# A change to a kernel

A Trainium2 kernel in raw Bass. Each change is traced through the code before it is run; then its result is given, and at the end why.

## The inputs

From the reference program:

~~~python
D_MODEL = 2048
BATCH = 1
SEQ = 256
DEPTH = 1
PLE_DIM = 256
D_MIX = D_MODEL
MLSTM_HEADS = 4
MLSTM_HEAD_DIM = (D_MIX // 2) // MLSTM_HEADS
MLSTM_WIDTH = MLSTM_HEADS * MLSTM_HEAD_DIM
MLSTM_CHUNK = 64
FOX_HEADS = 8
FOX_HEAD_DIM = (D_MIX - MLSTM_WIDTH) // FOX_HEADS
FOX_WIDTH = FOX_HEADS * FOX_HEAD_DIM
FOX_BLOCK = 128
D_FF = ((8 * D_MODEL // 3 + 255) // 256) * 256
CONV_WIDTH = 3
EPS = 1e-6
IN_SIZES = (MLSTM_WIDTH, MLSTM_WIDTH, MLSTM_WIDTH, MLSTM_WIDTH, MLSTM_HEADS, MLSTM_HEADS,
            FOX_WIDTH, FOX_WIDTH, FOX_WIDTH, FOX_HEADS)
IN_TOTAL = sum(IN_SIZES)
D_MIX_2 = D_MODEL
CONV_W = D_MIX_2 // 2
CONV_GROUPS = 16
GLA_HEADS = 4
GLA_DV = D_MIX_2 - CONV_W
HEAD_V = GLA_DV // GLA_HEADS
GLA_DK = GLA_DV // 2
HEAD_K = GLA_DK // GLA_HEADS
GATE_RANK = 16
GATE_TAU = 16
CHUNK = 64
CONV_K = 3
D_FF_2 = 5632
D_IN = 3 * CONV_W + 2 * GLA_DK + 2 * GLA_DV + GATE_RANK
_drawn_inputs = setup_inputs
def setup_inputs(seed=0):
    out = dict(first_inputs(seed))
    for name, value in second_inputs(seed + 1).items():
        if name != "x":
            out[name + "_2"] = value
    return out
def setup_inputs(seed=0):
    import zlib
    import numpy as np
    out = dict(_drawn_inputs(seed))
    spreads = {}
    factors = {'mlstm_out_g': 7.127,
     'fox_q_g': 8.0,
     'fox_k_g': 8.0,
     'ffn_norm_g': 3.949,
     'conv_b': 5.588,
     'ple_norm_g': 200.0,
     'b_mod_2': 4.752,
     'mix_pre_w_2': 12.787,
     'mix_post_w_2': 42.672,
     'gate_w2_2': 3.214,
     'gate_b_2': 200.0,
     'gla_norm_w_2': 200.0,
     'ffn_pre_w_2': 19.517,
     'ffn_post_w_2': 43.632}
    for name, (base, spread) in spreads.items():
        noise = np.random.default_rng([zlib.crc32(name.encode()), seed]).standard_normal(out[name].shape)
        drawn = base * np.exp(spread * noise) if base else spread * noise
        out[name] = __import__('jax').numpy.asarray(drawn.astype(out[name].dtype))
    for name, factor in factors.items():
        out[name] = (out[name] * factor).astype(out[name].dtype)
    return out
~~~

## The kernel

This version passes the check below. Parts that the changes do not touch are left out, as marked.

~~~python
from concourse import bass, mybir
F32 = mybir.dt.float32
F32R = mybir.dt.float32r
I32 = mybir.dt.int32
ALU = mybir.AluOpType
ACT = mybir.ActivationFunctionType
AX_X = mybir.AxisListType.X
P = 128
T = 256
D = 2048
KC = D // P
EPS = 1e-6
STRIP = 512
NB = STRIP // P
GK = 2
# ... lines 16 to 24 left out
MOD_HALVES = D // MOD_IN
# ... lines 26 to 28 left out
NORM_CHUNKS = (2, 2, 4, 4, 4)
# ... lines 30 to 43 left out
class Layer:
# ... lines 45 to 51 left out
        self.g0, self.n0, self.h0 = Layer.count_g, Layer.count_n, Layer.count_h
# ... lines 53 to 73 left out
    def mod_tiles(self, i, s, j):
        if self.mod is None:
            return ()
        if not self.unrolled:
            half = self.per_pair // 2
# ... lines 79 to 92 left out
    def end(self):
# ... lines 94 to 115 left out
class Steps:
    def __init__(self, eng, sem):
        self.eng, self.sem, self.n, self.i, self.per = eng, sem, 0, None, 0
    def mark(self, ins):
        ins.then_inc(self.sem, 1)
        self.n += 1
    def wait(self):
        self.eng.wait_ge(self.sem, self.n if self.i is None else self.i * self.per + (self.n - self.first * self.per))
    def do(self, ins):
        self.mark(ins)
        self.wait()
# ... lines 127 to 135 left out
def for_pairs(eng, layer, body, steps=None, per=0, peel=False):
# ... lines 137 to 148 left out
def two_block_kernel(nc, a, out):
    layers = plan_layers()
# ... lines 151 to 189 left out
    def sb(name, shape, dt=F32, over=None, skip=0):
        size = 4
        for n in shape[1:]:
            size *= n
        if over is None:
            offset = at[0]
            at[0] += -(-size // 32) * 32
        else:
            offset = place[over] + skip
        place[name] = offset
        return nc.alloc_sbuf_tensor_at(name, shape, dt, offset=offset)
# ... lines 201 to 205 left out
    xr = sb("xr", [P, 2, D])
# ... lines 207 to 215 left out
    mod_part = sb("mod_part", [P, MOD_HALVES, 6 * KC])
    mod_w = sb("mod_w", [P, MOD_RING, MOD_IN])
    c_row = sb("c_row", [P, D])
    conv_tmp = sb("conv_tmp", [P, NB, T], over="mod_w")
    ident = sb("ident", [P, P])
    ones = sb("ones", [P, P])
    causal = sb("causal", [P, P])
    causalT = sb("causalT", [P, P])
    up1_rstd = sb("up1_rstd", [P, T], over="causal")
    half = sb("half", [P, NB, T])
    act_out = sb("act_out", [P, NB, T])
# ... lines 227 to 233 stand in the diff
        return mix[:, :, :].rearrange("p b t -> p (b t)")[:, blk * T:blk * T + n]
    xn = mixcols(40, 2 * D).rearrange("p (t d) -> p t d", t=2)
    shifted = mix[:, 0:16, :]
    sig = mixcols(16, 2 * D).rearrange("p (t d) -> p t d", t=2)
    z1 = mixcols(16, 2 * D).rearrange("p (t d) -> p t d", t=2)
    p_rows = mixcols(12, 512).rearrange("p (t d) -> p t d", t=2)
    in1_diag = mixcols(56, T).rearrange("p (t n) -> p t n", t=2)
# ... lines 241 to 247 stand in the diff
        return stat[:, m, 0:8].rearrange("p (t k) -> p t k", k=4)[:, :, k0:k1]
    def mean_part(m):
        return stat[:, m, 8:10]
    def deviation(m, t=None):
        return stat[:, m, 10:12] if t is None else stat[:, m, 10 + t:11 + t]
    def rstd_of(m, t=None):
        return stat[:, m, 12:14] if t is None else stat[:, m, 12 + t:13 + t]
    def strip_cols(k):
        return slice(k * STRIP, (k + 1) * STRIP)
    OUTER = [(t, slice(h * (D // 2), (h + 1) * (D // 2))) for t in range(2) for h in range(2)]
    OUTER_LAST = OUTER[0:2] + [(1, strip_cols(k)) for k in range(4)]
# ... lines 259 to 272 left out
    evac_done = sem("evac_done")
    mod_full = [sem(f"mod_full{i}") for i in range(MOD_RING)]
    mod_used = sem("mod_used")
    names = """gain_loaded par_loaded c_loaded gate_loaded gate2_loaded p_loaded gw2_loaded consts cleared pad2_zeroed masks_made
        x_turned cact_made row_sq y_sq var_made std_made hn_hi x_ready
        diag_made rstd_spread rstd_copied xn_made xn_turned row_half gate_rstd gate_vec_made gate_vec_stored gain_row_loaded gain_row_0_loaded
        gate_hi gate_lo gate_ps gate_half gate_sum gate_ln gates_ready y_hi
        m_scores m_arg m_masked m_exp m_weighed m_num m_floor m_h m_sq m_ss m_var m_std m_og m_y
        f_sq f_var f_std f_scaled f_cols f_queries f_normed cols_turned cols_made
# ... lines 282 to 288 stand in the diff
    FOX_SQUARES = {(0, 3): ((0, 0, 0), (0, 0, 1)), (0, 4): ((0, 1, 0), (0, 1, 1)),
                   (2, 7): ((1, 0, 0),), (3, 0): ((1, 0, 1),), (3, 1): ((1, 1, 0),), (3, 4): ((1, 1, 1),)}
    FOX_NORM = {1: 0, 4: 1}
    FOX_PAIR = {2: 0, 3: 1, 5: 2, 6: 3}
    MLSTM = {7: 0, 8: 1, 10: 2, 11: 3}
    MLSTM_NORM = {8: 0, 9: 1, 11: 2}
    GLA_DECAY = {2: 0, 4: 1, 6: 2, 8: 3}
# ... lines 296 to 325 left out
    g_sq, g_sd, g_one = mix[:, 76:78, :], mix[:, 78, :], mix[:, 84, :]
    g_cum = mix[:, 72:76, :]
    g_log = mix[:, 76:80, :]
    g_qk = mix[:, 60:68, :]
# ... lines 330 to 343 left out
    shift_m, scale_m, gate_m, shift_f, scale_f, gate_f = (modT[:, k * KC:(k + 1) * KC] for k in range(6))
# ... lines 345 to 347 left out
    with block as block:
# ... lines 349 to 354 left out
            def stream(name):
                layer = layers[name]
                def pair(i):
                    for s in range(2):
                        for j in range(layer.G):
                            slot = layer.slot_int(i, s, j) if layer.unrolled else layer.slot(s, j)
                            if name == "in1a" and s == 0 and j in (0, 2, RING):
                                for k in {0: (0,), 2: (1,), RING: (2, 3)}[j]:
                                    load_x(k)
                            sp.wait_ge(lo_made, layer.group(i, s, j) + 1)
                            sp.dma_start(w_raw[:, slot, :, :], source[name](i, s, j)).then_inc(w_full[slot], 16)
                for_pairs(sp, layer, pair)
# ... lines 367 to 374 left out
        def _(pool):
# ... lines 376 to 397 left out
            pool.dma_start(c_row[:, :], a["c_2"].broadcast_to([P, D])).then_inc(S["c_loaded"], 16)
# ... lines 399 to 406 left out
            pool.wait_ge(evac_done, 2 + layers["down1"].end)
            pool.dma_start(g_raw2, a["gates_2"]).then_inc(S["gate2_loaded"], 16)
            pool.dma_start(gate_w2, a["gate_w2_2"][0]).then_inc(S["gw2_loaded"], 16)
            pool.wait_ge(evac_done, 2 + layers["in2"].n0 + 1)
# ... lines 411 to 423 left out
            pool.wait_ge(evac_done, 2 + layers["up2"].end)
# ... lines 425 to 427 left out
        def _(act):
            steps = Steps(act, S["act_step"])
            tally = Tally()
            def wait(name, by=1):
                act.wait_ge(S[name], tally.next(name, by))
            def split_hi(layer, i, s, j):
# ... lines 434 to 442 left out
                nc.scalar.activation(w_hi[:, slot, :, :], w_raw[:, slot, :, :], ACT.Copy).then_inc(hi_made, 1)
            def copy_half(layer, i, s):
# ... lines 445 to 448 left out
                nc.scalar.activation(half[:, :, :], PS[:, st:st + NB, T:2 * T], ACT.Copy).then_inc(half_made, 1)
            def stream(name, piece=None, side=None, evac=None, opening=None):
                layer = layers[name]
                def pair(i, first=False):
                    for s in range(2):
                        for j in range(layer.G):
                            if layer.lead > 1 and layer.last_strip(i, s):
                                if j == layer.G - layer.lead:
                                    evac(layer, i, s, 0)
                                if j == layer.G - 1:
                                    evac(layer, i, s, 1)
                            elif j == layer.G - 1:
                                if not layer.in_rows(i, s):
                                    copy_half(layer, i, s)
                                elif evac:
                                    evac(layer, i, s, None)
                            if not (layer.late and layer.from_end(i, s, j) == 1):
                                split_hi(layer, i, s, j)
                            if opening and s == 0 and (first or layer.unrolled and i == 0):
                                opening(j)
                            if piece and (s or not first):
                                piece(layer, i if s else i - 1, 1 - s, j)
                            if side:
                                side(2 * i + s, j)
                for_pairs(act, layer, pair, peel=piece is not None)
            def all_out(name):
                act.wait_ge(evac_done, 2 + layers[name].end)
            def row_squares(m, k, out=square_out):
                for t in range(2):
                    ins = nc.scalar.activation(out[:, t, :], xr[:, t, strip_cols(k)], ACT.Square, accum_out=part(m, t, k))
                ins.then_inc(S["row_sq"], 1)
            def half_squares(m, t, k, src, made, out=square_out):
                nc.scalar.activation(out[:, t, :], src, ACT.Square, accum_out=part(m, t, k)).then_inc(S[made], 1)
            def post_squares(m, half):
                def evac(layer, i, s, half_strip):
                    k = 2 * i + s
                    bank = 4 * ((layer.n0 + s) % 2)
                    for t in range(2) if half_strip is None else (half_strip,):
                        if half_strip == 0:
                            act.wait_ge(S["row_half"], half)
                        else:
                            act.wait_ge(w_used, layer.group(i, s, layer.G - 1) + 1 + RING)
                        half_squares(m, t, k, PS[:, bank + t, :], "y_sq")
# ... lines 492 to 501 stand in the diff
            def preload(func):
                steps.wait()
                steps.mark(nc.scalar.activation(table_of[:, :], ones[:, 0:1], func))
            def squares_beside(name, m):
                def side(n, j):
                    if n and j == 2:
                        act.wait_ge(evac_done, layers[name].n0 + n + 2)
                        row_squares(m, n - 1)
                return side
            def std(m, t=None):
                wait("var_made")
                nc.scalar.activation(deviation(m, t), deviation(m, t), ACT.Sqrt).then_inc(S["std_made"], 1)
            def norm_hi(name, gain, shift, q):
                c0, n = sum(NORM_CHUNKS[:q]), NORM_CHUNKS[q]
                wait("xn_turned")
                turned = norm_turned(name, q)
                for b in range(n):
                    c = c0 + b
                    to = xs[:, c, 0:T] if q < NORM_WHOLE else shifted[:, c, :]
                    ins = nc.scalar.activation(to, turned[:, b, :], ACT.Identity, scale=gain[:, c:c + 1], bias=shift[:, c:c + 1])
                if q >= NORM_WHOLE:
# ... lines 523 to 531 stand in the diff
                    if j < 2:
                        norm_hi(name, gain, shift, 3 + j)
                return opening
            def scaled_hi(src, gain, k, at=int):
                for b in range(NB):
                    c = NB * k + b
                    ins = nc.scalar.activation(xs[:, at(c), 0:T], src[:, b, :], ACT.Copy, scale=par[:, PCOL[gain] + c:PCOL[gain] + c + 1])
                ins.then_inc(S["hn_hi"], 1)
            def gate_hi(raw, n):
                for k in range(4):
                    nc.scalar.activation(g_hi[:, 4 * k:4 * k + 4, 0:n], raw[:, 4 * k:4 * k + 4, :], ACT.Copy)\
                        .then_inc(S["gate_hi"], 1)
            def gate_half(ps, n):
                wait("gate_ps")
                nc.scalar.activation(act_out[0:n, 0, :], PS[0:n, ps + 3, T:2 * T], ACT.Copy).then_inc(S["gate_half"], 1)
# ... lines 547 to 553 left out
            for k in range(2):
                x_hi(k)
                for slot in (2 * k, 2 * k + 1):
                    act.wait_ge(w_full[slot], 16)
                    act.wait_ge(w_used, slot + 1)
                    nc.scalar.activation(w_hi[:, slot, :, :], w_raw[:, slot, :, :], ACT.Copy).then_inc(hi_made, 1)
            def in1_norm(n, j):
                if (n, j) in ((0, 0), (0, 2)):
                    x_hi(2 + j // 2)
                if (n, j) in ((0, 1), (0, 3)):
# ... lines 564 to 567 left out
                    ins.then_inc(S["row_sq"], 1)
# ... lines 569 to 586 left out
            def split_upper(c, blk, x=xs):
                nc.scalar.activation(x[:, c:c + 4, 0:T], mix[:, blk:blk + 4, :], ACT.Copy).then_inc(S["y_hi"], 1)
# ... lines 589 to 605 left out
            def mixers1(n, j):
# ... lines 607 to 616 left out
                if n in FOX_NORM and j == 2:
                    q0 = 32 + NB * FOX_NORM[n]
                    wait("f_cols")
                    nc.scalar.activation(mix[:, q0:q0 + NB, :], turned_in(ps, 2), ACT.Copy).then_inc(S["f_queries"], 1)
                if n in FOX_PAIR:
# ... lines 622 to 626 left out
                    if j == 5:
                        for e in range(2):
                            wait("f_turned")
                            nc.scalar.activation(fox_lT(h + e), PS[:, ps + e, 0:3 * P], ACT.Copy).then_inc(S["f_copied"], 1)
# ... lines 631 to 634 left out
                if n in MLSTM:
# ... lines 636 to 648 left out
                    if j == 6:
                        wait("m_h")
                        nc.scalar.activation(m_sq, mix[:, 2 * h:2 * h + 2, :], ACT.Square).then_inc(S["m_sq"], 1)
                for f, e, t in FOX_SQUARES.get((n, j), ()):
                    act.wait_ge(evac_done, 2 + layers["in1b"].n0 + 3 * f + e - 1)
                    for b in range(NB):
                        c = 2 * NB * t + NB * e + b
                        ins = nc.scalar.activation(fox_sq[:, c * P:(c + 1) * P], fox_rows(e, f, t, b), ACT.Square,
                                                   accum_out=fox_ss[:, c:c + 1])
# ... lines 658 to 697 left out
            def hidden(func, at, base):
                def piece(layer, i, s, j):
# ... lines 700 to 702 left out
                    if s == 1 and j == at:
                        act.wait_ge(S["h2_made"], i + (base + 1))
                        nc.scalar.activation(hs[:, bass.ds(i * NB, NB), 0:T], half[:, :, :], ACT.Copy).then_inc(S["h2_hi"], 1)
                return piece
            def down_side(up, piece):
                def side(n, j):
# ... lines 709 to 725 left out
            def gate_out(first):
                def evac(layer, i, s, _):
# ... lines 728 to 747 left out
            def store_gain(name, n, k):
                wait("gain_turned")
                nc.scalar.activation(gain_turned[:, :], PS[0:KC, spare(name, n) + 2, 0:P], ACT.Copy).then_inc(S["gain_copied"], 1)
                wait("gain_copied")
                act.dma_start(gate_rows[k].rearrange("(c p) -> c p", p=P), gain_turned[:, :]).then_inc(S["gate_vec_stored"], 16)
            def load_gain(name, n, k):
                act.wait_ge(S["gate_vec_stored"], 16 * (k + 1))
                act.wait_ge(evac_done, 2 + layers[name].n0 + n)
                act.dma_start(gain_row, gate_rows[k:k + 1, strip_cols(n)].broadcast_to([P, STRIP])).then_inc(S["gain_row_loaded"], 16)
# ... lines 757 to 778 left out
            def mixers2(n, j):
# ... lines 780 to 782 left out
                if (n, j) == (1, 4):
                    wait("g_pre", GH)
# ... lines 785 to 787 left out
                if (n, j) == (1, 6):
                    nc.scalar.activation(g_log, g_log, ACT.Ln, bias=1.0).then_inc(S["g_ln"], 1)
                if n in GLA_DECAY and j == gla_first(n) + 2:
                    wait("g_arg")
                    nc.scalar.activation(g_qk, g_qk, ACT.Exp, scale=1.0 / GATE_TAU).then_inc(S["g_decay"], 1)
                if n in GLA_NORM and j == 3:
                    wait("g_var")
                    nc.scalar.activation(g_sd, g_sd, ACT.Sqrt).then_inc(S["g_std"], 1)
                if n in GLA_HEAD and j == 5:
                    h = GLA_HEAD[n]
                    wait("g_out")
                    nc.scalar.activation(g_sq.rearrange("p b t -> p (b t)"), PS[:, ps + 1, :], ACT.Square).then_inc(S["g_sq"], 1)
                    nc.scalar.activation(mixcols(48 + 2 * h, 2 * T), PS[:, ps + 1, :], ACT.Copy).then_inc(S["g_o"], 1)
                if n == 11 and j in (1, 2):
                    wait("c_y")
                    split_upper(0, NB * (j - 1), cf[j - 1])
                if (n, j) == (11, 3):
                    act.wait_ge(evac_done, layers["in2"].n0 + n + 2)
                    nc.scalar.activation(mix[:, 40:44, :], mix[:, 40:44, :], ACT.Silu).then_inc(S["r_silu"], 1)
                if (n, j) == (11, 4):
                    store_gain("in2", 11, 0)
            stream("in2", side=mixers2, opening=in2_opening)
            act.wait_ge(w_used, RING + layers["in2"].end_g)
            wait("g_y")
            split_upper(8, 48)
            all_out("in2")
            nc.scalar.activation(mix[:, 44:48, :], mix[:, 44:48, :], ACT.Silu).then_inc(S["r_silu"], 1)
            wait("g_y")
            split_upper(12, 52)
            def out2_side(n, j):
                if j == 2:
# ... lines 819 to 831 stand in the diff
            def down2_beside(n, j):
                down2_side(n, j)
                if (n, j) == (1, 13):
                    store_gain("down2", 1, 1)
                if n and j == layers["down2"].G - 8:
                    load_gain("down2", n, 1)
                if (n, j) == (1, layers["down2"].G - 7):
                    act.dma_start(gain_row_0, gate_rows[1:2, strip_cols(0)].broadcast_to([P, STRIP])).then_inc(S["gain_row_0_loaded"], 16)
                if (n, j) == (1, 1):
                    preload(ACT.Sqrt)
            stream("down2", side=down2_beside, evac=post_squares(POSTF, 3))
        @block.vector
        def _(dve):
# ... lines 845 to 847 left out
            def wait(name, by=1):
                dve.wait_ge(S[name], tally.next(name, by))
            def mod_tile(layer, i, m):
# ... lines 851 to 853 left out
                V.scalar_tensor_tensor(w, w, 1.0, c, ALU.mult, ALU.mult,
                                       accum_out=mod_part[:, m % MOD_HALVES, bass.ds(block, 1)]).then_inc(mod_used, 1)
# ... lines 856 to 869 left out
            def stream(name, evac, per=0, piece=None, side=None, opening=None, early=None):
                layer = layers[name]
                def pair(i, first=False):
                    for s in range(2):
                        for j in range(layer.G):
                            ps = PS[:, 4 * ((layer.n0 + s) % 2):4 * ((layer.n0 + s) % 2) + NB, :]
                            if layer.lead > 1 and layer.last_strip(i, s):
                                if j == layer.G - layer.lead:
                                    evac(layer, i, s, ps, 0)
                                if j == layer.G - 1:
                                    evac(layer, i, s, ps, 1)
                            elif j == layer.G - 1 and evac:
                                if not layer.in_rows(i, s):
                                    dve.wait_ge(half_made, layer.halved(i, s))
                                evac(layer, i, s, ps, None)
                            if not (layer.late and layer.from_end(i, s, j) <= 2):
                                split_lo(layer, i, s, j)
                            if opening and s == 0 and (first or layer.unrolled and i == 0):
                                opening(j)
                            if early:
                                early(2 * i + s, j)
                            for m in layer.mod_tiles(i, s, j):
                                mod_tile(layer, i, m)
                            if piece and (s or not first):
                                piece(layer, i if s else i - 1, 1 - s, j)
                            if side:
                                side(2 * i + s, j)
                for_pairs(dve, layer, pair, steps, per, peel=piece is not None)
# ... lines 898 to 901 left out
            def strip_used(layer, i, s):
                dve.wait_ge(w_used, layer.group(i, s, layer.G - 1) + 1 + RING)
            def every_block(row):
                return row.rearrange("p (b t) -> p b t", b=1).broadcast_to([P, NB, T])
            def to_listed(strips, rstd=None):
                def evac(layer, i, s, ps, _):
# ... lines 908 to 917 left out
                    elif rstd is None:
                        V.tensor_tensor(mix[:, blk:blk + NB, :], ps[:, :, 0:T], half[:, :, :], ALU.add).then_inc(evac_done, 1)
# ... lines 920 to 924 left out
            def to_rows(layer, i, s, ps, _):
                x = xr[:, :, strip_cols(2 * i + s)]
                strip_used(layer, i, s)
                V.tensor_tensor(x, x, ps[:, 0:2, :], ALU.add).then_inc(evac_done, 1)
            def early_mean(m):
                steps.do(V.tensor_reduce(mean_part(m), parts(m, 0, 3), AX_X, ALU.add))
                steps.do(V.tensor_scalar(mean_part(m), mean_part(m), 1.0 / D, EPS, ALU.mult, ALU.add))
            def last_mean(m, t=None):
                if t is None:
                    last, mean = parts(m, 3, 4)[:, :, 0], mean_part(m)
                else:
                    last, mean = part(m, t, 3), stat[:, m, 8 + t:9 + t]
                V.scalar_tensor_tensor(deviation(m, t), last, 1.0 / D, mean, ALU.mult, ALU.add).then_inc(S["var_made"], 1)
            def whole_mean(m, n):
                steps.do(V.tensor_reduce(mean_part(m), parts(m, 0, n), AX_X, ALU.add))
                V.tensor_scalar(deviation(m), mean_part(m), 1.0 / D, EPS, ALU.mult, ALU.add).then_inc(S["var_made"], 1)
# ... lines 941 to 948 stand in the diff
                    ins.then_inc(S["xn_made"], 1)
                def lo(q):
                    c0, n = sum(NORM_CHUNKS[:q]), NORM_CHUNKS[q]
                    turned = norm_turned(name, q)
                    wait("hn_hi")
                    if q >= NORM_WHOLE:
                        V.tensor_tensor(xs[:, c0:c0 + n, T:2 * T], shifted[:, c0:c0 + n, :], xs[:, c0:c0 + n, 0:T].bitcast(F32),
                                        ALU.subtract).then_inc(S["x_ready"], 1)
                        return
                    for b in range(n):
                        ins = V.tensor_scalar(shifted[:, c0 + b, :], xs[:, c0 + b, 0:T].bitcast(F32), shift[:, c0 + b:c0 + b + 1], None,
                                              ALU.subtract)
                    steps.do(ins)
                    for b in range(n):
                        c = c0 + b
# ... lines 964 to 970 stand in the diff
                scale(3)
                lo(1)
                late_lo(after, 2)
                scale(4)
                lo(2)
                late_lo(after, 1)
                def opening(j):
                    if j < 2:
                        lo(3 + j)
                return opening
# ... lines 981 to 1009 left out
            def in1_norm(n, j):
                if (n, j) in ((0, 0), (0, 2)):
                    scaled_lo(x_turned(2 + j // 2), "mix_norm_g", 2 + j // 2)
                if (n, j) == (0, 3):
                    wait("row_sq", 2)
# ... lines 1015 to 1024 left out
                if (n, j) == (1, 3):
# ... lines 1026 to 1031 left out
                    V.tensor_scalar(g, g, par[0:GATES, N_PAR:N_PAR + 1], None, ALU.add).then_inc(S["gate_sum"], 1)
# ... lines 1033 to 1071 left out
            def mlstm_var(ps):
                wait("m_ss")
                V.tensor_scalar(m_sd, PS[:, ps + 3, 0:T], 1.0 / MD, EPS, ALU.mult, ALU.add).then_inc(S["m_var"], 1)
# ... lines 1075 to 1085 left out
            def mixers1(n, j):
                ps = spare("in1b", n)
                if n in FOX_SUMS and j == 5:
                    wait("f_sq", 4)
                    V.tensor_scalar(fox_rstd, fox_ss, 1.0 / FD, EPS, ALU.mult, ALU.add).then_inc(S["f_var"], 1)
# ... lines 1091 to 1215 left out
            def down_side(up, piece):
                def side(n, j):
# ... lines 1218 to 1243 left out
            def to_embed(first):
                def evac(layer, i, s, ps, _):
# ... lines 1246 to 1300 left out
            def gla_merge(h, l, ps):
                bank, c0 = gla_place(l)
                if l == 0:
                    V.tensor_copy(g_sc[:, P:2 * P], PS[:, ps, 0:P]).then_inc(S["g_merged"], 1)
                    return
                mask = masks[:, l - 1:l, :] if l < 8 else ident[:, :].rearrange("p (k n) -> p k n", k=1)
                dve.wait_ge(S["g_merged"], 9 * h + l)
                V.copy_predicated(g_sc.rearrange("p (k n) -> p k n", n=P)[:, 0:3:2, :], mask.bitcast(I32).broadcast_to([P, 2, P]),
                                  PS[:, ps + bank, c0:c0 + T].rearrange("p (k n) -> p k n", n=P)).then_inc(S["g_merged"], 1)
            def gla_gate(f):
                wait("r_silu")
                o = mix[:, 48 + NB * f:52 + NB * f, :]
                V.tensor_tensor(o, o, mix[:, 40 + NB * f:44 + NB * f, :], ALU.mult).then_inc(S["g_y"], 1)
            def mixers2(n, j):
# ... lines 1315 to 1318 left out
                if (n, j) == (1, 4):
                    gb = pcols("gate_b_2", GH)
                    wait("g_lr")
                    for h in range(GH):
                        V.tensor_scalar(g_cum[:, h, :], PS[:, ps + 1 + h // 2, (h % 2) * T:(h % 2 + 1) * T], gb[:, h:h + 1], None,
                                        ALU.add).then_inc(S["g_pre"], 1)
                    steps.mark(V.memset(g_one, 1.0))
                if (n, j) == (1, 7):
                    wait("g_pre", GH)
                    wait("g_ln")
# ... lines 1329 to 1333 left out
                if (n, j) == (1, 3):
                    dve.wait_ge(evac_done, layers["in2"].n0 + n + 2)
# ... lines 1336 to 1338 left out
                if n in GLA_DECAY and 0 <= j - gla_first(n) - 3 < 2:
                    if j == gla_first(n) + 3:
                        dve.wait_ge(evac_done, layers["in2"].n0 + n + 2)
                    gla_decayed(GLA_DECAY[n], j - gla_first(n) - 3)
                if n in GLA_HEAD and j in (1, 3):
# ... lines 1344 to 1348 left out
                    wait("g_score")
                    for l in range(4) if j == 1 else range(4, 9):
                        gla_merge(h, l, ps)
                if n in GLA_NORM and j == 2:
                    wait("g_ss")
                    V.tensor_scalar(g_sd, PS[:, ps + 3, 0:T], 1.0 / GDV, EPS, ALU.mult, ALU.add).then_inc(S["g_var"], 1)
                if n in GLA_NORM and j == 5:
                    wait("g_std")
# ... lines 1357 to 1361 left out
                if n in CONV_HALF:
                    c0 = NB * CONV_HALF[n]
                    u, y, cw = mix[:, 8 + c0:12 + c0, :], mix[:, 16 + c0:20 + c0, :], pcols("conv_w_2", 24)
                    if j == 4:
                        dve.wait_ge(evac_done, layers["in2"].n0 + n + 2)
# ... lines 1367 to 1376 left out
                if n == 10 and j in (3, 4):
                    b = NB * (j - 3)
                    dve.wait_ge(evac_done, layers["in2"].n0 + n + 2)
                    V.tensor_tensor(mix[:, b:b + NB, :], mix[:, b:b + NB, :], mix[:, 16 + b:16 + b + NB, :], ALU.mult)\
                        .then_inc(S["c_y"], 1)
# ... lines 1382 to 1389 left out
            def over_tokens(row):
                return row.rearrange("p (b n) -> p b n", b=1).broadcast_to([P, 2, STRIP])
            def to_post(m, z, made, pieces):
                def outer(t):
                    for at_t, c in pieces:
                        if at_t == t:
                            V.scalar_tensor_tensor(xr[:, t, c], z[:, t, c], rstd_of(m, t), xr[:, t, c], ALU.mult, ALU.add)\
                                .then_inc(S[made], 1)
                def evac(layer, i, s, ps, t):
                    k = 2 * i + s
                    c = strip_cols(k)
                    if t is None and m == POSTF and k == 0:
                        wait("y_sq", 2)
                        V.tensor_copy(z[:, :, c], ps[:, 0:2, :]).then_inc(evac_done, 1)
                        return
                    if t is None:
                        wait("gain_row_loaded", 16)
                        wait("y_sq", 2)
                        V.tensor_tensor(z[:, :, c], ps[:, 0:2, :], over_tokens(gain_row), ALU.mult).then_inc(evac_done, 1)
                        if k == 2:
                            early_mean(m)
                        return
                    if t == 0:
                        wait("gain_row_loaded", 16)
                    wait("y_sq")
                    last_mean(m, t)
                    ins = V.tensor_tensor(z[:, t, c], ps[:, t, :], gain_row, ALU.mult)
                    if t == 0:
                        steps.mark(ins)
                    else:
                        ins.then_inc(evac_done, 1)
                    rstd(m, t)
# ... lines 1422 to 1432 stand in the diff
                if j == 0:
                    conv_params("ffn_conv_w_2", i * NB + s * FB, 3, 2 * FB)
                if j < 2 or (j == 2 and s == 1):
                    steps.do(conv(half, dst, j))
                elif j == 2:
                    conv(half, dst, j).then_inc(evac_done, 1)
# ... lines 1439 to 1444 left out
            def down2_beside(n, j):
# ... lines 1446 to 1450 left out
                if (n, j) == (2, 1):
                    wait("gain_row_0_loaded", 16)
                    dve.wait_ge(evac_done, 2 + layers["down2"].n0 + 1)
# ... lines 1454 to 1457 left out
        def _(pe):
            tally = Tally()
            M = nc.tensor.matmul
            def wait(name, by=1):
                pe.wait_ge(S[name], tally.next(name, by))
            def all_out(name):
                pe.wait_ge(evac_done, 2 + layers[name].end)
            operands_before = {"in1a": 0, "in2": 3 * (KC // NB),
                               "up2": 3 * (KC // NB) + len(NORM_CHUNKS)}
            def stream(name, x, ready=None, first=None, chunks=(4, 4, 4, 4), side=None, norm=False, opening=None):
                layer = layers[name]
                last_k = layer.G * GK - 1
                def pair(i, turn=False):
                    for s in range(2):
# ... lines 1472 to 1475 left out
                        for j in range(layer.G):
# ... lines 1477 to 1489 left out
                            def rows_half(t, j):
                                slot = layer.slot_int(i, s, j)
                                for k in range(GK):
# ... lines 1493 to 1495 left out
                                    begin, end = (j, k) == (0, 0), (j, k) == (layer.G - 1, GK - 1)
# ... lines 1497 to 1515 left out
                            elif layer.in_rows(i, s):
# ... lines 1517 to 1519 left out
                                elif j == layer.G - layer.lead:
# ... lines 1521 to 1523 left out
                                    ins.then_inc(S["row_half"], 1)
                                ins = rows_half(1, j)
                            if not layer.in_rows(i, s):
                                cs = [GK * j + k for k in range(GK)]
                                begin, end = j == 0, j == layer.G - 1
# ... lines 1529 to 1562 left out
                                turn_normed(name, 2 + j)
                            if opening and turn and s == 0:
                                opening(j)
                            if side:
                                side(2 * i + s, j)
                for_pairs(pe, layer, pair, peel=norm or opening is not None)
            def blocks_of(tile):
# ... lines 1570 to 1575 stand in the diff
                        ins = nc.tensor.transpose(turned[:, b, t * P:(t + 1) * P], xn[:, t, (c0 + b) * P:(c0 + b + 1) * P], ident[:, :])
                ins.then_inc(S["xn_turned"], 1)
            def keep_running(name, n):
                pe.wait_ge(evac_done, layers[name].n0 + 1)
                for _ in range(n):
                    M(PS[:, 4 * (layers[name].n0 % 2) + 1, 0:P], ones[:, :], ident[:, :], start=True, stop=True)
            def turn_strip(name, n, k):
# ... lines 1583 to 1588 left out
            def turn_gain(name, n, gain):
                wait("gate_vec_made")
                nc.tensor.transpose(PS[0:KC, spare(name, n) + 2, 0:P], gain, ident[:, :]).then_inc(S["gain_turned"], 1)
# ... lines 1592 to 1624 left out
            def in1_norm(n, j):
# ... lines 1626 to 1635 left out
                if (n, j) == (1, 2):
                    pe.wait_ge(evac_done, layers["in1a"].n0 + 3)
# ... lines 1638 to 1671 left out
            def mixers1(n, j):
                ps = spare("in1b", n)
                if j == 1:
                    pe.wait_ge(evac_done, layers["in1b"].n0 + n + 2)
# ... lines 1676 to 1729 left out
            def mixers1_end(n, j):
                if (n, j) == (0, layers["out1"].G - 1):
                    pe.wait_ge(S["m_var"], MH)
                if n and j == 3:
                    pe.wait_ge(evac_done, layers["out1"].n0 + n + 2)
# ... lines 1735 to 1750 left out
            def after_up(up, n, j):
                if n == 0 and GK * (j + 1) == FB - NB:
                    pe.wait_ge(evac_done, 2 + layers[up].end)
            def down1_side(n, j):
                after_up("up1", n, j)
                if n and j == 3:
                    pe.wait_ge(evac_done, layers["down1"].n0 + n + 2)
# ... lines 1758 to 1779 left out
            def mixers2(n, j):
                ps = spare("in2", n)
                if j == 1:
                    pe.wait_ge(evac_done, layers["in2"].n0 + n + 2)
                if (n, j) == (1, 1):
                    gate_block(ps, GATES2)
                if (n, j) == (1, 4):
# ... lines 1787 to 1791 left out
                    ins.then_inc(S["g_lr"], 1)
                if n in GLA_HEAD and j in (1, 3):
                    h = GLA_HEAD[n]
                    if j == 1:
                        wait("g_qk")
                    else:
                        pe.wait_ge(S["g_merged"], 9 * h + 4)
# ... lines 1799 to 1807 left out
                    ins.then_inc(S["g_score"], 1)
                if n in GLA_HEAD and j == 5:
                    h = GLA_HEAD[n]
                    values = turned_values(32 + NB * (h // 2))
                    wait("g_merged", 9)
# ... lines 1813 to 1815 left out
                    ins.then_inc(S["g_out"], 1)
                if n in GLA_NORM and j == 1:
                    wait("g_sq")
                    for v in range(2):
                        ins = M(PS[:, ps + 3, 0:T], ones[:, :], g_sq[:, v, :], start=(v == 0), stop=(v == 1))
                    ins.then_inc(S["g_ss"], 1)
                if (n, j) == (11, 3):
                    turn_gain("in2", 11, gate_m)
                if j == layers["in2"].G - 1:
                    if n == 11:
                        wait("gain_copied")
                    if n == 1:
                        wait("g_pre", GH)
                    if n in GLA_HEAD:
                        wait("g_o")
                    if n in GLA_NORM:
                        pe.wait_ge(S["g_var"], GLA_NORM[n] + 1)
# ... lines 1833 to 1839 stand in the diff
                if (n, j) == (1, 13):
                    pe.wait_ge(evac_done, 2 + layers["down2"].n0 + 1)
                    turn_gain("down2", 1, gate_f)
                if (n, j) == (1, layers["down2"].G - 1):
                    wait("gain_copied")
            stream("down2", blocks_of(hs), side=down2_side)
_WHOLE = ["x", "p", "w_in", "w_out", "w_up", "w_down", "w_ple_gate", "w_ple_proj", "c_2", "w_in_2", "gate_w2_2", "w_out_2",
# ... lines 1847 to 1879 left out
~~~

## The check

Each version is built for the chip and then run in the instruction-level simulator with its race detector on. The run must end, and the outputs must be finite and agree with the reference within bounds. A version can fail by a data race, a semaphore race, a deadlock, NaN or inf, wrong values, a read of memory that it has not written, or a refusal by the build. The simulator fills memory that was never written with NaN and refuses most reads of bytes that still belong to an earlier tile.

## Change 1, to the kernel above

~~~diff
--- before.py
+++ after.py
@@ -227,7 +227,7 @@
     conv_p = sb("conv_p", [P, 4, NB])
     table_of = sb("table_of", [P, 1])
     fox_qk_g = sb("fox_qk_g", [P, 1])
-    stat = sb("stat", [P, 7, 16])
+    stat = sb("stat", [P, 10, 16])
     gain_turned = sb("gain_turned", [KC, P])
     PS = nc.alloc_psum_tensor("PS", [P, 8, STRIP], F32)
     def mixcols(blk, n):
@@ -241,7 +241,8 @@
     square_out = act_out[:, :, :].rearrange("p (t b) n -> p t (b n)", t=2)
     gain_row = half[:, 2:4, :].rearrange("p a n -> p (a n)")
     gain_row_0 = half[:, 0:2, :].rearrange("p a n -> p (a n)")
-    IN1, FFN1, PLE, MIX2, POST2, FFN2, POSTF = range(7)
+    IN1, FFN1, PLE, MIX2, POST2, FFN2, POSTF, Z_Z, X_Z, X_X = range(10)
+    cross_out = half[:, 0:2, :].rearrange("p a n -> p (a n)")
     def part(m, t, k):
         return stat[:, m, 4 * t + k:4 * t + k + 1]
     def parts(m, k0, k1):
@@ -282,7 +283,7 @@
         gain_turned gain_copied gate_rows_stored neg_F_loaded neg_M_loaded neg_FM_loaded
         f_logits f_max f_exp f_probs f_turned f_copied f_out f_ready
         conv_made gelu_made h2_made h2_hi p_turned p_hi p_ready
-        c_y r_silu g_lr g_pre g_ln g_arg g_decay g_qk g_score g_merged g_out g_sq g_o g_ss g_var g_std g_y
+        z_made z_sq f0_ready x0_scaled c_y r_silu g_lr g_pre g_ln g_arg g_decay g_qk g_score g_merged g_out g_sq g_o g_ss g_var g_std g_y
         embedded mixed res_made stored dve_step act_step""".split()
     S = {n: sem(n) for n in names}
     FOX_SUMS = {0: 0, 3: 1}
@@ -492,10 +493,6 @@
                         if half_strip is not None:
                             std(m, t)
                 return evac
-            def outer_squares(m, k):
-                wait("mixed")
-                t, c = OUTER[k]
-                nc.scalar.activation(xn[:, t, c], xr[:, t, c], ACT.Square, accum_out=part(m, t, k % 2)).then_inc(S["row_sq"], 1)
             def late_hi(name):
                 layer = layers[name]
                 split_hi(layer, layer.pairs - 1, 1, layer.G - 1)
@@ -523,9 +520,11 @@
                     steps.do(ins)
                     ins = nc.scalar.activation(xs[:, c0:c0 + n, 0:T], shifted[:, c0:c0 + n, :], ACT.Copy)
                 ins.then_inc(S["hn_hi"], 1)
-            def norm_start(name, gain, shift, after):
+            def norm_start(name, gain, shift, after, between=None):
                 norm_hi(name, gain, shift, 0)
                 norm_hi(name, gain, shift, 1)
+                if between:
+                    between()
                 late_hi(after)
                 norm_hi(name, gain, shift, 2)
                 def opening(j):
@@ -819,13 +818,31 @@
                     load_gain("out2", n, 0)
                 if (n, j) == (2, 1):
                     preload(ACT.Sqrt)
-                if (n, j) == (3, 5):
-                    outer_squares(FFN2, 0)
-            stream("out2", side=out2_side, evac=post_squares(POST2, 2))
-            for k in range(1, 4):
-                outer_squares(FFN2, k)
-            std(FFN2)
-            up2_opening = norm_start("up2", scale_f, shift_f, "out2")
+                if n and j == 3:
+                    act.wait_ge(evac_done, 2 + layers["out2"].n0 + n)
+                    for t in range(2):
+                        ins = nc.scalar.activation(xn[:, t, strip_cols(n - 1)], z1[:, t, strip_cols(n - 1)], ACT.Square,
+                                                   accum_out=part(Z_Z, t, n - 1))
+                    ins.then_inc(S["z_sq"], 1)
+            y_squares = post_squares(POST2, 2)
+            def scale_first(k):
+                nc.scalar.activation(xn[:, 0, strip_cols(k)], xr[:, 0, strip_cols(k)], ACT.Copy, scale=rstd_of(FFN2, 0))\
+                    .then_inc(S["x0_scaled"], 1)
+            def out2_squares(layer, i, s, t):
+                y_squares(layer, i, s, t)
+                if t is None:
+                    return
+                wait("z_made")
+                half_squares(Z_Z, t, 3, z1[:, t, strip_cols(3)], "z_sq", xn[:, :, strip_cols(3)])
+                std(FFN2, t)
+                if t == 0:
+                    wait("f0_ready")
+                    for k in range(2):
+                        scale_first(k)
+                else:
+                    scale_first(2)
+            stream("out2", side=out2_side, evac=out2_squares)
+            up2_opening = norm_start("up2", scale_f, shift_f, "out2", between=lambda: scale_first(3))
             up2_piece = hidden(ACT.Silu, 4, layers["up1"].pairs)
             stream("up2", piece=up2_piece, opening=up2_opening)
             down2_side = down_side("up2", up2_piece)
@@ -941,8 +958,11 @@
             def rstd(m, t=None):
                 wait("std_made")
                 steps.do(V.reciprocal(rstd_of(m, t), deviation(m, t)))
-            def norm_start(name, gain, shift, after):
+            def norm_start(name, gain, shift, after, scale_with=None):
                 def scale(q):
+                    if scale_with:
+                        scale_with(q)
+                        return
                     c, n = sum(NORM_CHUNKS[:q]), NORM_CHUNKS[q]
                     for t in range(2):
                         ins = V.tensor_scalar(xn[:, t, c * P:(c + n) * P], xr[:, t, c * P:(c + n) * P], rstd_of(m, t), None, ALU.mult)
@@ -964,7 +984,7 @@
                         ins = V.scalar_tensor_tensor(xs[:, c, T:2 * T], turned[:, b, :], gain[:, c:c + 1], shifted[:, c, :],
                                                      ALU.mult, ALU.subtract)
                     ins.then_inc(S["x_ready"], 1)
-                m = {"in2": MIX2, "up2": FFN2}[name]
+                m = MIX2
                 for q in range(3):
                     scale(q)
                 lo(0)
@@ -1422,11 +1442,80 @@
                     dve.wait_ge(evac_done, 2 + layer.n0 + k + t)
                     outer(t)
                 return evac
-            stream("out2", to_post(POST2, z1, "mixed", OUTER))
-            wait("row_sq", 4)
-            whole_mean(FFN2, 2)
-            rstd(FFN2)
-            up2_opening = norm_start("up2", scale_f, shift_f, "out2")
+            def chunk_cols(q):
+                c, n = sum(NORM_CHUNKS[:q]), NORM_CHUNKS[q]
+                return slice(c * P, (c + n) * P)
+            def add_post(t, c):
+                steps.do(V.scalar_tensor_tensor(xr[:, t, c], z1[:, t, c], rstd_of(POST2, t), xr[:, t, c], ALU.mult, ALU.add))
+            def cross_sum(t, k):
+                c = strip_cols(k)
+                return V.scalar_tensor_tensor(cross_out, z1[:, t, c], 1.0, xr[:, t, c], ALU.mult, ALU.mult, accum_out=part(X_Z, t, k))
+            def squares_early():
+                wait("z_sq", 3)
+                steps.do(V.tensor_reduce(mean_part(Z_Z), parts(Z_Z, 0, 3), AX_X, ALU.add))
+                steps.mark(V.tensor_scalar(mean_part(Z_Z), mean_part(Z_Z), 1.0 / D, None, ALU.mult))
+                steps.do(V.tensor_reduce(mean_part(X_Z), parts(X_Z, 0, 3), AX_X, ALU.add))
+                steps.mark(V.tensor_scalar(mean_part(X_Z), mean_part(X_Z), 2.0 / D, None, ALU.mult))
+                steps.do(V.tensor_reduce(mean_part(X_X), parts(MIX2, 0, 4), AX_X, ALU.add))
+                steps.do(V.tensor_scalar(mean_part(X_X), mean_part(X_X), 1.0 / D, EPS, ALU.mult, ALU.add))
+            def sum_var(t):
+                r = rstd_of(POST2, t)
+                zz, xz, xx = (stat[:, m, 8 + t:9 + t] for m in (Z_Z, X_Z, X_X))
+                steps.mark(V.scalar_tensor_tensor(xz, part(X_Z, t, 3), 2.0 / D, xz, ALU.mult, ALU.add))
+                wait("z_sq")
+                steps.do(V.scalar_tensor_tensor(zz, part(Z_Z, t, 3), 1.0 / D, zz, ALU.mult, ALU.add))
+                steps.do(V.scalar_tensor_tensor(xz, zz, r, xz, ALU.mult, ALU.add))
+                steps.do(V.scalar_tensor_tensor(xx, xz, r, xx, ALU.mult, ALU.add))
+                V.tensor_scalar(deviation(FFN2, t), xx, EPS, None, ALU.max).then_inc(S["var_made"], 1)
+            def to_mixed(layer, i, s, ps, t):
+                k = 2 * i + s
+                c = strip_cols(k)
+                if t is None:
+                    wait("gain_row_loaded", 16)
+                    wait("y_sq", 2)
+                    V.tensor_tensor(z1[:, :, c], ps[:, 0:2, :], over_tokens(gain_row), ALU.mult).then_inc(evac_done, 1)
+                    dve.wait_ge(evac_done, 2 + layer.n0 + k + 1)
+                    for u in range(2):
+                        steps.do(cross_sum(u, k))
+                    if k == 2:
+                        early_mean(POST2)
+                    return
+                if t == 0:
+                    wait("gain_row_loaded", 16)
+                    dve.wait_ge(S["row_half"], 2)
+                else:
+                    strip_used(layer, i, s)
+                V.tensor_tensor(z1[:, t, c], ps[:, t, :], gain_row, ALU.mult).then_inc(S["z_made"], 1)
+                wait("y_sq")
+                last_mean(POST2, t)
+                wait("z_made")
+                if t == 0:
+                    steps.mark(cross_sum(t, k))
+                else:
+                    cross_sum(t, k).then_inc(evac_done, 1)
+                    dve.wait_ge(evac_done, 2 + layer.end)
+                rstd(POST2, t)
+                if t == 0:
+                    add_post(0, slice(0, D // 2))
+                    sum_var(0)
+                    add_post(0, slice(D // 2, D))
+                    wait("std_made")
+                    V.reciprocal(rstd_of(FFN2, 0), deviation(FFN2, 0)).then_inc(S["f0_ready"], 1)
+                else:
+                    add_post(1, chunk_cols(0))
+                    sum_var(1)
+                    add_post(1, chunk_cols(1))
+                    rstd(FFN2, 1)
+            def out2_side(n, j):
+                if (n, j) == (3, 3):
+                    squares_early()
+            def up2_scale(q):
+                if q > 1:
+                    add_post(1, chunk_cols(q))
+                V.tensor_scalar(xn[:, 1, chunk_cols(q)], xr[:, 1, chunk_cols(q)], rstd_of(FFN2, 1), None, ALU.mult)\
+                    .then_inc(S["xn_made"], 1)
+            stream("out2", to_mixed, side=out2_side)
+            up2_opening = norm_start("up2", scale_f, shift_f, "out2", up2_scale)
             def up2_piece(layer, i, s, j):
                 base = layers["up1"].pairs
                 dst = act_out if s == 0 else conv_tmp
@@ -1570,6 +1659,8 @@
                 return lambda c: tile[:, c, :]
             def turn_normed(name, q):
                 wait("xn_made")
+                if name == "up2":
+                    pe.wait_ge(S["x0_scaled"], (1, 1, 2, 3, 4)[q])
                 c0, turned = sum(NORM_CHUNKS[:q]), norm_turned(name, q)
                 for b in range(NORM_CHUNKS[q]):
                     for t in range(2):
@@ -1833,7 +1924,7 @@
             keep_running("in2", 15)
             stream("in2", blocks_of(xs), ready=16, chunks=NORM_CHUNKS, side=mixers2, norm=True)
             stream("out2", lambda c: cf[c // NB][:, c % NB, :] if c < 2 * NB else xs[:, c, :], ready=21)
-            keep_running("up2", 26)
+            keep_running("up2", 14)
             stream("up2", blocks_of(xs), ready=25, chunks=NORM_CHUNKS, norm=True)
             def down2_side(n, j):
                 after_up("up2", n, j)
~~~

### Trace

1. Hunks in order.
- `stat` grows from [P,7,16] to [P,10,16], 192 more bytes a partition; rows Z_Z=7, X_Z=8, X_X=9.
- `cross_out` aliases `half[:, 0:2, :]`, 512 columns, the bytes of `gain_row_0`.
- New semaphores: `z_made z_sq f0_ready x0_scaled`.
- ScalarE: `outer_squares` and its `wait("mixed")` go; `norm_start` gains `between`; out2 gains Square of `z1` into `xn` with sums in Z_Z, `std(FFN2, t)` per half, and `scale_first` writing `xn[:, 0]`.
- VectorE: `norm_start` gains `scale_with`; `to_mixed` replaces `to_post(POST2, ...)`; the FFN2 variance is built from sums, xx + r·(2xz + r·zz).
- TensorE: `turn_normed` waits on `x0_scaled` with (1,1,2,3,4); `keep_running` 26 to 14.

2. Do the counts meet? Strips k=0..2 are whole (t None); k=3 runs t=0, then t=1.
- `z_sq`: the side gives 1, 2, 3 at n=1..3, j=3; the halves give 4 and 5. VectorE waits for 3 at (3,3), then 4 and 5.
- `var_made`, VectorE order: POST2 t0, FFN2 t0, POST2 t1, FFN2 t1. The ScalarE `std` calls come in the same order, and each `wait("std_made")` follows it.
- `evac_done`: one per whole strip, one from `cross_sum(1, 3)`: four, as in `to_post`. With strip k raising it to `2 + n0 + k + 1`, the side's wait `2 + n0 + n` means strip n-1 is in `z1`.
- `row_sq` loses four increments and `wait("row_sq", 4)` together; no printed later wait uses it. `mixed` loses increments and waits together.
All tallies balance.

3. Can the last strip cycle? t=0: ScalarE raises `y_sq`, waits `var_made`. VectorE waits `row_half` 2 (the value in `post_squares(POST2, 2)`), writes `z1`, raises `z_made`, waits `y_sq`, raises `var_made`, waits `std_made`. ScalarE gives it, squares `z1`, raises `z_sq` 4. VectorE `sum_var(0)` raises `var_made`; ScalarE `std(FFN2, 0)`; VectorE raises `f0_ready`. t=1 repeats the chain after `w_used`. `squares_early` at (3,3) must precede the t=0 evac at j = G - lead; `lead` is set in left-out lines. Evac precedes side within a j, so G - lead must be at least 4; with G=8 (16 chunks, GK=2) that is lead at most 4. The removed `(3, 5)` side waited on `mixed`, which came after the t=0 evac, so G - lead is at most 5. The printed lines do not show that G - lead is at least 4, and show no cycle.

4. PSUM banks. In `to_post` VectorE read `ps[:, t, :]` after `wait("y_sq")`. In `to_mixed` the half-strip read comes first:
`dve.wait_ge(S["row_half"], 2)`, then `V.tensor_tensor(z1[:, t, c], ps[:, t, :], gain_row, ...)`, and only then `wait("y_sq")`.
ScalarE waits on the same `row_half` value and runs `half_squares(m, t, k, PS[:, bank + t, :], "y_sq")`, with bank = 4·((n0+s)%2), the base of `ps`. Both read bank+t on all 128 partitions, released by one increment. For t=1 both wait on `w_used` ≥ group + 1 + RING and read bank+1. Does anything else order them? For t=0, VectorE's earlier `wait("z_sq", 3)` covers only ScalarE work at (3,3), before its evac. For t=1, VectorE's earlier waits, such as `std_made` of t=0, also cover only ScalarE work before its read. ScalarE's `wait("z_made")` comes after its read. Nothing orders the two reads. The Trainium skill, "PSUM — Partial Sum Buffer", states that two engines on one bank × quadrant at once raise a collision error, a ScalarE read against a VectorE read included, and that colliding readers get wrong data. This is an unordered bank conflict at both halves of strip 3.

5. `cross_out` bytes. `gain_row` is `half[:, 2:4]`, disjoint, so `load_gain` does not touch it. Consecutive `cross_sum` writes: `steps.do` after each on whole strips; the t=0 `steps.mark` is covered by the `steps.do` in `rstd`; t=1 by the `evac_done` wait on `2 + layer.end`. Earlier use of `half` by in2 ends at its last evac; VectorE passed `gain_row_loaded` for n=0, issued after ScalarE waited `2 + out2.n0`. The next `copy_half` in up2 follows `xn_turned`, hence `xn_made`, hence the last `cross_sum`. Ordered.

6. `xr` reads against writes. `cross_sum(0, 3)` reads `xr[:, 0, 1536:2048]` before `add_post(0, D//2:D)`; the `steps.do` in `rstd(POST2, 0)` lies between. `cross_sum(1, 3)` completes before `add_post(1, ...)`. X_Z is therefore taken from the unmixed x. `add_post(1, chunk_cols(q))` runs for q=0, 1 in `to_mixed` and q=2..4 in `up2_scale`: columns 0:256, 256:512, 512:1024, 1024:1536, 1536:2048, each once.

7. `parts(MIX2, 0, 4)`: does it hold the squares of x in four parts? `whole_mean(m, n)` and `row_squares` are shaped for it, but the MIX2 writes are in left-out lines. No printed line between in2 and out2 changes `xr`. The algebra matches mean((x + r z)²) + EPS, floored at EPS.

8. `stat` reads on VectorE. `zz` and `xz` marks in `squares_early` are covered by the later `steps.do`. In `sum_var` the marked `xz` update is covered by the `steps.do` on `zz`, whose wait counts both marks. ScalarE's `std(FFN2, 0)` works on column 10, t=1 on column 11; the reciprocals write columns 12 and 13, apart.

9. `xn` on ScalarE. `scale_first(k)` overwrites `xn[:, 0, strip k]` that the side squares wrote. Those raised `z_sq` 1..3; the t=0 half raised 4; VectorE waited for 4 before `f0_ready`, which ScalarE waits on. `scale_first(2)` and `(3)` come later still. `xr[:, 0]` is complete at `f0_ready`, since both `add_post(0, ...)` are `steps.do`. VectorE's `xn[:, 1, 1536:2048]` write follows `wait("z_sq")` 5. Earlier use of `mix` blocks 40..56 by in2: `xs` splits of blocks 48 and 52 are ScalarE instructions whose results out2's matmuls needed before the first evac.

10. `x0_scaled` on TensorE. q=0, 1 need strip 0 (1); q=2 strip 1 (2); q=3 strip 2 (3); q=4 strip 3 (4). `scale_first(3)` follows `norm_hi` 0 and 1, which need turns 0 and 1 only; the q=4 turn comes in the stream. No cycle.

11. Operands. One PSUM input in each `tensor_tensor`; pointer scalars are fp32 [P,1] in SBUF; `accum_out` on `scalar_tensor_tensor` is a VectorE instruction with SBUF operands from partition 0. `keep_running` writes the same bank fewer times.

12. Weighing. Counts, SBUF order and algebra close on printed lines; MIX2 parts and `lead` rest on left-out lines. The one fault shown is step 4: the read of `ps[:, t, :]` moved ahead of `wait("y_sq")`, with no ordering on any schedule against ScalarE's read of the same bank, at t=0 and t=1 of out2's last strip. It comes before any effect of the new variance. The forecast is a PSUM bank conflict reported as a race; a pass would need the detector to let two readers of one bank through.

Verdict before the run: it fails with a data race (chance of passing: 30 in 100).

### Result

The version failed with a data race.

~~~text
PsumBankConflict: PSUM bank conflict (core 0): Activation READ(PS) and the earlier DVE READ(PS) both use PSUM bank 4, partitions 0-31, and nothing orders them: the earlier instruction is DVE instruction #1553 and engine Activation is only synchronized with DVE instructions through #1546.
Prior Instruction I-6095 : DVE TensorTensor wait:S[row_half]>=2 out=[dt.float32@mix_56_set+5632:[[22528, 128], [1, 512]]] in=[dt.float32@PS_set+2048:[[4096, 128], [1, 512]], dt.float32@half_74_set+512:[[1024, 128], [1, 512]]] op=AluOpType.mult  update:S[z_made]++1
Current Instruction I-3328 : ACT Activation wait:S[row_half]>=2 out=[dt.float32@act_out_75_set:[[1024, 128], [1, 512]], dt.float32@stat_79_set+67:[[160, 128], [1, 1]]] in=[dt.float32@PS_set+2048:[[4096, 128], [1, 512]], 0, 1, 0] func=ActivationFunctionType.Square  update:S[y_sq]++1
~~~

## Trying a fix

Step 4 found it. DVE I-6095 (instruction #1553) and ACT I-3328 both read bank 4, each released by `row_half>=2`; ACT knows DVE only through #1546. The t=1 half has the same gap. `wait("y_sq")` must precede each `z1` multiply.

~~~diff
--- before.py
+++ after.py
@@ -1486,6 +1486,6 @@
                 else:
                     strip_used(layer, i, s)
+                wait("y_sq")
                 V.tensor_tensor(z1[:, t, c], ps[:, t, :], gain_row, ALU.mult).then_inc(S["z_made"], 1)
-                wait("y_sq")
                 last_mean(POST2, t)
                 wait("z_made")
~~~

`y_sq` rises when ScalarE's square has finished reading the bank, so each VectorE multiply now follows it. ScalarE needs nothing from that multiply before raising `y_sq`; its `std` and `wait("z_made")` come later, so no cycle forms. Counts and space stay unchanged, and both halves are covered. What remains open is a second fault behind the first: the left-out writes of `parts(MIX2, 0, 4)`, `lead`, or reuse of `xn` and `half`. These look sound on printed lines. Chance of passing: 82 in 100.

The patched version passed the check.

The run confirms the patch in the simulator, though the patched version was not run on a chip. It cures the fault at both halves of strip 3, and gives up only the overlap of each multiply with ScalarE's Square on the same bank. The kept `row_half` and `strip_used` waits are now implied by `y_sq`. The try's "must" is too strong. With VectorE's multiply left in front of its `wait("y_sq")`, moving ScalarE's `wait("z_made")` ahead of `y_squares` at the two halves would also order the reads. That version was not run, and it cannot be added on top of the patch, since each engine would then wait for the other.

## Why change 1 failed

The Trainium skill, "PSUM — Partial Sum Buffer", gives the rule: two engines may not use one bank × quadrant at once, even when both only read. The passing kernel's `to_post` had the same multiply, protected by a `wait("y_sq")` in front of it.

A chip would be harmed where the reads overlap: the skill page reports a collision error and wrong data for colliding readers.

The trace in hindsight. Step 4 decided it, by the right cause. The message names t=0; the t=1 conflict in the next bank follows from the same lines but was not reported by a run, and the patch orders it too. The result settles step 12's doubt: the detector refuses two unordered readers of a bank. Step 3 rested on the left-out `lead` and an assumed G=8, step 7 on the left-out MIX2 writes, step 2 on left-out `row_sq` waits. The patched version leaves all three as they were, so they close in the simulator.

To carry over. When an engine's access to a PSUM bank is moved ahead of a wait, check whether that wait also kept it apart from another engine's access to the same bank and quadrant, reads included. A shared wait on the matmul orders each reader after the writer, not one reader after the other.
